# A change to a kernel

A Trainium2 kernel in raw Bass. Each change is traced through the code before it is run; then its result is given, and at the end why.

## The inputs

From the reference program:

~~~python
D_MODEL = 1024
BATCH = 1
SEQ = 256
DEPTH = 1
PLE_DIM = 256
EPS = 1e-6
RET_HEADS = 4
RET_DK = 128
RET_DV = 128
RET_CHUNK = 128
SWA_HEADS = 8
SWA_KV_HEADS = 2
SWA_GROUP = SWA_HEADS // SWA_KV_HEADS
SWA_HD = 64
WINDOW = 128
N_GROUPS = 4
EXPERTS_PER_GROUP = 8
N_EXPERTS = N_GROUPS * EXPERTS_PER_GROUP
EXPERT_FF = 256
TOP_K = 2
RET_QK = RET_HEADS * RET_DK
RET_V = RET_HEADS * RET_DV
SWA_Q = SWA_HEADS * SWA_HD
SWA_KV = SWA_KV_HEADS * SWA_HD
IN_SPLITS = (RET_QK, RET_QK, RET_V, RET_V, SWA_Q, SWA_KV, SWA_KV, D_MODEL, D_MODEL)
IN_WIDTH = sum(IN_SPLITS)
DEPTH_2 = 2
CTX_LEN = 256
GRID_W = 64
N_BRANCHES = 3
NA_HEADS = 8
NA_HEAD_DIM = 64
NA_WIDTH = NA_HEADS * NA_HEAD_DIM
NA_WIN_H = 8
NA_WIN_W = 16
GM_GROUPS = 4
GM_CHUNK = 128
GM_GROUP_DIM = 128
GM_WIDTH = GM_GROUPS * GM_GROUP_DIM
MLA_HEADS = 8
MLA_Q_RANK = 256
MLA_KV_RANK = 128
MLA_NOPE = 64
MLA_ROPE = 32
MLA_V = 64
MLA_QK = MLA_NOPE + MLA_ROPE
ROPE_AXIS_PAIRS = MLA_ROPE // 4
ROPE_THETA = 10000.0
def setup_inputs(seed=0):
    out = dict(first_inputs(seed))
    for name, value in second_inputs(seed + 1).items():
        if name != "x":
            out[name + "_2"] = value
    return out
def setup_inputs(seed=0):
    import zlib
    import numpy as np
    out = dict(_drawn_inputs(seed))
    spreads = {}
    factors = {'ret_gn_g': 3.67,
     'q_norm_g': 4.237,
     'k_norm_g': 4.325,
     'b_router_group': 3.081,
     'b_router_expert': 2.678,
     'ple_gate_norm_g': 8.0,
     'ple_norm_g': 6.32,
     'ctx_2': 3.168,
     'g_norm1_2': 8.0,
     'g_norm2_2': 5.313,
     'na_q_gain_2': 8.0,
     'na_k_gain_2': 8.0,
     'na_rpb_2': 43.308,
     'gm_ln_g_2': 8.0,
     'gm_ln_b_2': 8.0,
     'gm_b_s_2': 8.0,
     'mla_cq_gain_2': 8.0,
     'mla_ckv_gain_2': 8.0,
     'mla_w_uq_2': 2.936,
     'mla_q_gain_2': 8.0,
     'mla_k_gain_2': 8.0,
     'attn_sinks': 8.0}
    for name, (base, spread) in spreads.items():
        noise = np.random.default_rng([zlib.crc32(name.encode()), seed]).standard_normal(out[name].shape)
        drawn = base * np.exp(spread * noise) if base else spread * noise
        out[name] = jnp.asarray(drawn.astype(out[name].dtype))
    for name, factor in factors.items():
        out[name] = (out[name] * factor).astype(out[name].dtype)
    return out
~~~

## The kernel

This version passes the check below. Parts that the changes do not touch are left out, as marked.

~~~python
from contextlib import ExitStack
import numpy as np
import concourse.bass as bass
from concourse import mybir
F32 = mybir.dt.float32
F32R = mybir.dt.float32r
ALU = mybir.AluOpType
ACT = mybir.ActivationFunctionType
AX = mybir.AxisListType
P = 128
D = 1024
KD = D // P
S = 256
ST = S // P
# ... lines 15 to 18 left out
N_GROUPS, PER_GROUP, FF = 4, 8, 256
N_EXP = N_GROUPS * PER_GROUP
FT = FF // P
# ... lines 22 to 24 left out
MLA_H, MLA_QK, MLA_NOPE, MLA_ROPE, MLA_V = 8, 96, 64, 32, 64
# ... lines 26 to 40 left out
LC_G, LC_B, LC_WS, LC_BS, N_LC = 0, 512, 1024, 1536, 2048
RING = 3
SLOT = 2048
CHUNK = 1024
BUFS = 3
# ... lines 46 to 52 left out
MOD_TILES = 6 * KD
MOD_LATE = 14
MOD_EARLY = 2 * KD
# ... lines 56 to 69 stand in the diff
        self.block_at = {}
        self.block_end = {}
        self.tiles = []
# ... lines 73 to 158 left out
def norms_behind(l, name):
    first, n = {"q": (0, 4), "cq": (4, 2), "u": (6, 4 if l == 0 else 2)}[name]
# ... lines 161 to 165 left out
    at = lambda name, n=512: w[:, C1[name]:C1[name] + n]
# ... lines 167 to 198 left out
        at = lambda name, n=512: w[:, C2[name]:C2[name] + n]
# ... lines 200 to 238 left out
def program(nc, t, out):
    plan = make_plan(t)
    ctx = ExitStack()
    with ctx:
        def sb(name, shape, dtype=F32):
            return ctx.enter_context(nc.sbuf_tensor(name, shape, dtype))
        def views(name, shape, name_r, shape_r):
            place = ExitStack()
            whole = place.enter_context(nc.sbuf_tensor(name, shape, F32))
            place.close()
            return whole, sb(name_r, shape_r, F32R)
# ... lines 250 to 257 stand in the diff
        SQ = sb("SQ", [P, 2, 512])
        SCR, CR = views("SCR", [P, BUFS * 2 * CHUNK], "CR", [P, BUFS, 2, CHUNK])
        R = sb("R", [P, 2, 512])
        TMP = sb("TMP", [P, 2, 512])
        CST = sb("CST", [P, 3, P])
        VEC = sb("VEC", [P, N_VEC])
        LC = sb("LC", [P, N_LC])
        ROPE = sb("ROPE", [P, 2 * S + 2 * MLA_QK])
# ... lines 266 to 268 left out
        JUNK = sb("JUNK", [P, D])
        IDS = sb("IDS", [P, GROUPS_O], mybir.dt.int32)
# ... lines 271 to 290 left out
        PIN = cut(13568, 2, S)
# ... lines 292 to 302 left out
        SC = cut(14336, 2, D)
        ROWS = SQ[:, :, :].rearrange("p a (b n) -> p (a b) n", b=2)
        K0 = RET_H * 384 + SWA_H * 2 * P
        UPPER, SLOTS, LOCAL = BR[:, K0:K0 + P], BR[:, K0 + P:K0 + P + ROUNDS], BR[:, K0 + P + ROUNDS:K0 + P + ROUNDS + 1]
# ... lines 307 to 317 left out
        RX, at = {}, 0
        for name, n in (("logits", 36 * ST), ("equal", 8 * ST), ("best", ST), ("gmax", ST), ("m1", ST), ("m2", ST),
                        ("dist", ST), ("ratio", ST), ("gw", ST), ("s", ST), ("group", N_GROUPS * ST),
                        ("gsub", N_GROUPS * ST), ("gexp", N_GROUPS * ST), ("e8", 8 * ST), ("rest", 8 * ST),
                        ("first", 8 * ST), ("second", 8 * ST), ("in_group", 32 * ST)):
            RX[name] = TMP[:, 1, at:at + n]
            at += n
        PAST = RT[:, 608:608 + 32 * ENOUGH].rearrange("p (j e) -> p j e", j=ENOUGH)
        VALS, WSLOT = SM[:, 296:304].rearrange("p (v t) -> p v t", v=4), SM[:, 304:306]
# ... lines 327 to 332 stand in the diff
        PL = cut(0, KD, S)
        PLSQ = cut(2048, KD, S)
        loaded_in = sem("loaded_in")
# ... lines 336 to 351 left out
                                                 sem("probs_ready"))
        pt_ready, pt_copied, o_ready, o_stored = (sem("pt_ready"), sem("pt_copied"), sem("o_ready"),
# ... lines 354 to 361 stand in the diff
        masks_ready, ranks_ready, rows_ready, rows_copied, ids_ready = (
            sem("masks_ready"), sem("ranks_ready"), sem("rows_ready"), sem("rows_copied"), sem("overflow_ids_ready"))
        h_turned, h_copied = sem("h_turned"), sem("h_copied")
        gather_ready, gathered, slots_copied = sem("gather_ready"), sem("gathered"), sem("slots_copied")
# ... lines 366 to 378 left out
        mw_landed = [sem(f"w_mod_landed{i}") for i in range(2)]
# ... lines 380 to 383 left out
        def lens(l):
            T = 2 * S if l == 0 else S
            return dict(
# ... lines 387 to 389 left out
                MK=BR[:, :].rearrange("p (h n) -> p h n", h=MLA_H),
# ... lines 391 to 406 left out
        def chunk_views(i):
            b, k0, kn, c0, cn = plan.chunks[i]
            _, _, kt, cols = plan.blocks[b]
            src = ring[:, b % RING, 0:kt * cols].rearrange("p (k n) -> p k n", k=kt)[:, k0:k0 + kn, c0:c0 + cn]
            return [src] + [CR[:, i % BUFS, p, 0:kn * cn].rearrange("p (k n) -> p k n", k=kn) for p in range(2)]
# ... lines 412 to 429 stand in the diff
                eng.wait_ge(y_ready, 2 * b + 2)
            else:
# ... lines 432 to 440 stand in the diff
        def gathered_bank(g, dp):
            return PS[:, (3, 0, 1, 2)[dp], :] if g == 0 else XG
# ... lines 443 to 501 left out
        def _(sp):
            for dst, src in ((X[:, :, 0:S], t["xT"].rearrange("(k p) n -> p k n", p=P)),
                             (VEC[:, :], t["vec"]), (CST[:, :, :], t["cst"])):
                sp.dma_start(dst, src).then_inc(loaded_x, 16)
            def wait_used(n):
                kind, count = plan.block_end[plan.blocks[n][0]]
                sp.wait_ge(tile_ready if kind == "tile" else lo_done, count)
            def load_block(n, fresh=False):
                name, src, kt, cols = plan.blocks[n]
                if n >= RING and not fresh:
                    wait_used(n - RING)
                sp.dma_start(ring[:, n % RING, 0:kt * cols].rearrange("p (k n) -> p k n", k=kt),
                             src.rearrange("(k p) n -> p k n", p=P)).then_inc(landed[n % RING], 16)
            for n in range(RING):
# ... lines 516 to 523 stand in the diff
            after_router = plan.tile_at["router1"] + 1
            def load_expert_chunk(n):
                r, c = divmod(n, EXP_CHUNKS)
# ... lines 527 to 529 left out
                elif n < NW:
                    sp.wait_ge(tile_ready, after_router)
                    if n >= 4:
                        sp.wait_ge(h_turned, 2 * ST * (n - 3))
# ... lines 534 to 540 stand in the diff
            n0 = plan.n_before_moe
            for n in range(n0, plan.block_at["w_B0gv0"]):
                if n < n0 + RING:
                    wait_expert_used(sp, EXPERT_CHUNKS - NW + min(n % RING, 1))
                load_block(n, fresh=n < n0 + RING)
            sp.wait_ge(x_ready, 2 * KD)
            sp.dma_start(BR[:, :], t["na_bias"][0]).then_inc(bias_loaded, 16)
            for n in range(plan.block_at["w_B0gv0"], len(plan.blocks)):
                load_block(n)
            for k in range(0, KD, 2):
                sp.wait_ge(x_ready, X_UPDATES - KD + k + 2)
                sp.dma_start(out[k * P:k * P + 2 * P].rearrange("(k p) n -> p k n", p=P), X[:, k:k + 2, 0:S]
                             ).then_inc(stored, 16)
            sp.wait_ge(stored, 16 * KD // 2)
        @block.gpsimd
        def _(gp):
            def load_mod(l, n):
# ... lines 558 to 591 stand in the diff
                gp.dma_start(SCM[st], t["c_rows"][:, st * D:st * D + D]).then_inc(c_between, 16)
            gp.wait_ge(tile_ready, plan.tile_at["B0mix3"] + 1)
            for n in range(MOD_EARLY, MOD_TILES):
                load_mod(0, n)
            gp.wait_ge(tile_ready, plan.tile_at["B0out7"] + 1)
            gp.dma_start(BR[:, 2 * D:4 * D], t["c_rows"]).then_inc(c_again, 16)
            gp.wait_ge(mod_used, MOD_TILES)
            gp.dma_start(LC[:, :], t["lc"][1]).then_inc(lc_loaded, 16)
            for n in range(MOD_TILES):
                load_mod(1, n)
            gp.wait_ge(mod_used, 2 * MOD_TILES)
            gp.dma_start(BR[:, :], t["na_bias"][1]).then_inc(bias1_loaded, 16)
        @block.tensor
        def _(pe):
# ... lines 606 to 640 left out
            def fm3(tile, T, x=None):
                bank = open_tile(tile)
                W = split_weights()
# ... lines 644 to 649 left out
            def fm3_first(tiles, T):
                banks = [open_tile(tile) for tile in tiles]
                W = [split_weights() for _ in tiles]
# ... lines 653 to 659 left out
            def tm3(name, n, cols):
                banks = [open_tile(f"{name}{j}") for j in range(n)]
                for q in range(4):
                    W = split_weights()
# ... lines 664 to 673 left out
            def tm3_small(name, n, cols, bias=None):
                W = split_weights()
# ... lines 676 to 761 left out
            def merge(L, n, T):
                for b in range(n):
                    yh, yl = branch_parts(b, T)
                    for hf in range(2):
                        for j in range(4):
                            fm3(f"{L}gate{b}{hf}{j}", T)
                        for j in range(4):
                            bank = open_tile(f"{L}o{b}{hf}{j}")
                            if j % 2 == 0:
                                W = split_weights()
# ... lines 772 to 800 left out
                fm3(f"rk{j}", S)
            tm3("rv", ST, 512)
# ... lines 803 to 809 stand in the diff
                pe.matmul(bank[:, S:S + P], RK[:, hd, P:S], RQ[:, hd, P:S], start=True, stop=True
                          ).then_inc(tile_ready, 1)
# ... lines 812 to 836 left out
            W = split_weights()
# ... lines 838 to 847 left out
            for i in range(4 * ST):
                if i >= 2 * ST:
                    pe.wait_ge(h_copied, i - 2 * ST + 1)
                j, half = i // 2 % ST, i % 2
# ... lines 852 to 855 left out
                mm.then_inc(h_turned, 1)
# ... lines 857 to 866 left out
            def gather(g, dp):
# ... lines 868 to 880 left out
                mm.then_inc(gathered, 1)
            def gate_up(b):
                if b:
                    pe.wait_ge(hid_copied, b)
                for q in range(4):
# ... lines 886 to 898 stand in the diff
                for v in range(2):
                    for i in range(4):
# ... lines 901 to 904 left out
            def turn_hidden(b):
                pe.wait_ge(hid_done, b + 1)
                for f in range(FT):
                    mm = pe.transpose(GU[:, f * P:f * P + P], HID[:, b % 2, f * P:f * P + P], IDENT)
                mm.then_inc(hid_turned, 1)
            def down(b, half):
                if half == 0:
# ... lines 912 to 914 left out
                if b:
                    pe.wait_ge(y_lo, 2 * b - 1 + half)
                for f in range(FT):
# ... lines 918 to 930 stand in the diff
                pe.wait_ge(y_lo, 2 * b + 2)
                pe.wait_ge(scatter_ready, b + 1)
# ... lines 933 to 939 left out
            for b in range(ROUNDS):
# ... lines 941 to 954 left out
            W = weights("ple")
# ... lines 956 to 966 left out
            for l in range(2):
# ... lines 968 to 1021 left out
                for i in range(2 * MLA_H):
# ... lines 1023 to 1031 left out
                    src = b["MQ"][0:MLA_QK, i, 0:S] if i < MLA_H else b["MK"][0:MLA_QK, i - MLA_H, 0:S]
                    pe.matmul(bank[0:MLA_QK, 0:S], ROT, src, start=True, stop=True).then_inc(tile_ready, 1)
# ... lines 1034 to 1065 left out
        def _(act):
# ... lines 1067 to 1073 left out
            def step(ins):
                c["step"] += 1
                ins.then_inc(act_step, 1)
                act.wait_ge(act_step, c["step"])
            def split(name):
                while c["chunk"] < plan.split_by[plan.tile_at[name]]:
# ... lines 1080 to 1086 left out
                    src, hi, _ = chunk_views(i)
                    act.activation(hi, src, ACT.Copy).then_inc(hi_done, 1)
# ... lines 1089 to 1099 left out
            def norm_square(k, src, sq, x_tiles=None):
# ... lines 1101 to 1104 left out
                act.activation(sq(k), src(k), ACT.Square).then_inc(squares, 1)
# ... lines 1106 to 1110 left out
            def norm_high(T, shift=None, where=NS):
                for k in range(KD):
                    for st in range(T // S):
# ... lines 1114 to 1116 left out
                        if shift is None:
                            act.activation(HH[:, k, at], where[:, k, at], ACT.Copy).then_inc(norm_hi, 1)
# ... lines 1119 to 1121 left out
            def evacuate(name, dst, func=ACT.Copy, M=P, T=512):
                act.activation(dst, bank(name)[0:M, 0:T], func).then_inc(freed["act"], 1)
# ... lines 1124 to 1158 left out
            def merge(L, ys, Y, T):
# ... lines 1160 to 1164 left out
                for b in range(n):
                    for hf in range(2):
                        if L == "B0" and b == 0 and hf:
                            act.wait_ge(c_between, 32)
                            for st in range(2):
                                act.activation(SCM[st], SCM[st], ACT.Silu).then_inc(silu_between, 1)
# ... lines 1171 to 1187 left out
            norm("n_mix", KD, lambda k: X[:, k, 0:S], lambda k: NS[:, k, 0:S], S, 1.0 / D)
            norm_high(S)
            for j in range(4):
                evacuate(f"sq{j}", QK[:, j, :], T=S)
            for j in range(SWA_KV):
# ... lines 1193 to 1199 stand in the diff
            qk = QK.rearrange("p j n -> p (j n)")
            for j in range(4):
# ... lines 1202 to 1234 left out
            def turned(i):
                act.wait_ge(h_turned, i + 1)
# ... lines 1237 to 1250 left out
            def copy_slots(g, dp):
                act.wait_ge(gathered, 4 * g + dp + 1)
                act.activation(XS[:, g % 2, 2 * dp:2 * dp + 2, :].rearrange("p d n -> p (d n)"), gathered_bank(g, dp),
                               ACT.Copy).then_inc(slots_copied, 1)
            def y_high(b, half):
                act.wait_ge(y_ready, 2 * b + half + 1)
                act.activation(YHI[:, half * 512:half * 512 + 512], YB[half], ACT.Copy).then_inc(y_hi, 1)
            for dp in range(4):
                copy_slots(0, dp)
            for b in range(ROUNDS):
                nxt = b // 2 + 1
                wait_expert_used(act, EXP_CHUNKS * b + 3)
# ... lines 1263 to 1268 left out
                if 2 * nxt < ROUNDS:
                    copy_slots(nxt, 2 * (b % 2))
                y_high(b, 0)
                if 2 * nxt < ROUNDS:
                    copy_slots(nxt, 2 * (b % 2) + 1)
                y_high(b, 1)
            wait_expert_used(act, EXPERT_CHUNKS - 1)
            for j in range(8):
# ... lines 1277 to 1282 stand in the diff
            for j in range(8):
                if j == 2:
# ... lines 1285 to 1291 left out
                if j >= 2:
                    norm_square(j - 2, lambda k: X[:, k, :], lambda k: NS[:, k, :], lambda k: f"pleg{k}")
            for l in range(2):
# ... lines 1295 to 1333 left out
                act.activation(rs, rs, ACT.Exp, scale=-0.5).then_inc(gv_rstd, 1)
# ... lines 1335 to 1370 left out
                if l == 0:
                    act.wait_ge(c_again, 16)
                    act.activation(SC2, SC2, ACT.Silu).then_inc(silu_again, 1)
# ... lines 1374 to 1395 left out
        def _(dve):
# ... lines 1397 to 1404 left out
            def step(ins):
                c["step"] += 1
                ins.then_inc(dve_step, 1)
                dve.wait_ge(dve_step, c["step"])
            def split(name):
                while c["chunk"] < plan.split_by[plan.tile_at[name]]:
                    c["chunk"] += 1
                    dve.wait_ge(hi_done, c["chunk"])
                    src, hi, lo = chunk_views(c["chunk"] - 1)
                    dve.tensor_tensor(lo, src, hi, ALU.subtract).then_inc(lo_done, 1)
# ... lines 1415 to 1431 left out
            def norm(n, src, dst, T, gain, r=0):
                wait_rstd()
                for k in range(n):
                    dve.scalar_tensor_tensor(out=dst(k), in0=src(k), scalar=gain(k), in1=R[:, r, 0:T],
                                             op0=ALU.mult, op1=ALU.mult).then_inc(normed, 1)
                c["normed"] += n
            def norm_split(T, gain, shift=None, where=NS):
                wait_rstd()
                parts = [(st, k) for k in range(KD) for st in range(T // S)]
                def scale(st, k):
                    at = slice(st * S, st * S + S)
                    dve.scalar_tensor_tensor(out=where[:, k, at], in0=X[:, k, at], scalar=gain(st, k), in1=R[:, 0, at],
                                             op0=ALU.mult, op1=ALU.mult).then_inc(scaled, 1)
# ... lines 1445 to 1464 left out
            def attention(units):
                u0 = c["unit"]
                c["unit"] += len(units)
                def maxima(u):
# ... lines 1469 to 1472 left out
                    if x["sink"] is None:
                        dve.tensor_reduce(nm, s, AX.X, ALU.max, negate=True).then_inc(negmax, 1)
                        return
                    step(dve.tensor_reduce(m, s, AX.X, ALU.max))
                    dve.tensor_scalar(nm, m, x["sink"], -1.0, ALU.max, ALU.mult).then_inc(negmax, 1)
# ... lines 1478 to 1497 left out
            def merge(L, ys, Y, T):
# ... lines 1499 to 1504 left out
                for b in range(n):
# ... lines 1506 to 1515 left out
                    for hf in range(2):
# ... lines 1517 to 1521 left out
                        for j in range(4):
# ... lines 1523 to 1527 left out
                            dst = y if b == 0 else TMP[:, j % 2, 0:T]
                            dve.tensor_tensor(dst, SG[:, j, 0:T], ps, ALU.mult).then_inc(freed["dve"], 1)
# ... lines 1530 to 1544 left out
            def route():
# ... lines 1546 to 1572 left out
                first, second = tiles("first", PER_GROUP), tiles("second", PER_GROUP)
# ... lines 1574 to 1583 left out
                dve.tensor_tensor(BOTH, PICK[:, 0], PICK[:, 1], ALU.add).then_inc(masks_ready, 1)
# ... lines 1585 to 1593 left out
            def places():
# ... lines 1595 to 1609 left out
                step(dve.scalar_tensor_tensor(out=GAP, in0=GAP, scalar=float(LANE), in1=FAR, op0=ALU.mult, op1=ALU.add))
                rank = GU[:, 0:64].rearrange("p (t e) -> p t e", t=ST)
                def twice(x):
                    return x.rearrange("p (o e) -> p o e", o=1).broadcast_to([P, ST, N_EXP])
                step(dve.scalar_tensor_tensor(out=POS, in0=rank, scalar=LANE - 0.5, in1=twice(GAP), op0=ALU.is_gt,
                                              op1=ALU.mult))
                step(dve.tensor_tensor(PLACE, rank, twice(BASE), ALU.add))
                step(dve.tensor_tensor(POS, POS, PLACE, ALU.add))
                pos = POS.rearrange("p t (o e) -> p o t e", o=1).broadcast_to([P, 2, ST, N_EXP])
                step(dve.tensor_tensor(CHOSEN, PICK, pos, ALU.mult))
                step(dve.tensor_reduce(VALS[:, 0:2, :], CHOSEN, AX.X, ALU.add))
            def overflow_ids(upto):
                ends = upto.rearrange("p (o e) -> p o e", o=1).broadcast_to([P, GROUPS_O, N_EXP])
# ... lines 1623 to 1629 stand in the diff
                if g >= 2:
                    dve.wait_ge(gathered, 4 * (g - 2) + 4)
                for j in range(ST):
                    step(dve.tensor_scalar(TG, IOTA[:, g, :], VALS[:, 0, j:j + 1], None, ALU.is_equal))
                    ins = dve.scalar_tensor_tensor(out=GAT[:, g % 2, j, :], in0=IOTA[:, g, :], scalar=VALS[:, 1, j:j + 1],
                                                   in1=TG, op0=ALU.is_equal, op1=ALU.add)
# ... lines 1636 to 1638 left out
            def scatter_matrix(b):
# ... lines 1640 to 1650 left out
                dve.scalar_tensor_tensor(out=SCA[:, b % 2, :], in0=ROWS[:, 1, :], scalar=at, in1=TW[:, 1, :],
                                         op0=ALU.is_equal, op1=ALU.add).then_inc(scatter_ready, 1)
            steps = [[(n, st) for n in range(MOD_TILES) for st in range(2 if l == 0 or n < 2 * KD else 1)]
                     for l in range(2)]
            def modulate_next(l):
                if c["mod"][l] == len(steps[l]):
                    return
                n, st = steps[l][c["mod"][l]]
                early = l == 0 and n < MOD_EARLY
                c["mod"][l] += 1
                done = sum(c["mod"])
                if st == 0 and n == 0:
                    dve.wait_ge((silu_c, silu_again)[l], 1)
                if l == 0 and st == 0 and n == MOD_EARLY:
                    dve.wait_ge(silu_between, 2)
                if done > 1:
# ... lines 1667 to 1674 stand in the diff
                    dve.nop().then_inc(mod_used, 1)
            def modulation_bias(l, n0, n1):
                b0 = VEC_AT["bmod"][0] + MOD_TILES * l
                for st in range(2):
                    last = n1 if l == 0 or st == 0 else min(n1, 2 * KD)
# ... lines 1680 to 1685 stand in the diff
            split("n_mix")
            norm_split(S, lambda st, k: vec("mix_g", k))
            for j in range(4):
# ... lines 1689 to 1694 left out
            for i in range(3):
# ... lines 1696 to 1698 left out
                dve.scalar_tensor_tensor(out=x, in0=x, scalar=vec("qn_g" if i < 2 else "kn_g"), in1=R[:, 1 - i % 2, :],
                                         op0=ALU.mult, op1=ALU.mult).then_inc(hn_done, 1)
            c["hn"] = 3
            for name in four("rq") + four("rk") + ["rv0", "rv1"] + four("rg"):
# ... lines 1703 to 1709 stand in the diff
                if hd >= 2:
                    dve.wait_ge(tile_ready, plan.tile_at[f"ret_y{hd - 2}"] + 1)
                dve.tensor_tensor(RSM[:, hd % 2, :], BRET[:, hd, :], ps[:, 0:384], ALU.mult).then_inc(masked, 1)
# ... lines 1713 to 1715 left out
            for j in range(2):
                name = f"ret_mean{j}"
                at = slice(j * 512, j * 512 + 512)
                dve.scalar_tensor_tensor(out=yr[:, at], in0=bank(name), scalar=-1.0 / RET_D, in1=yr[:, at],
                                         op0=ALU.mult, op1=ALU.add).then_inc(freed["dve"], 1)
# ... lines 1721 to 1727 left out
            for hd in range(RET_H):
# ... lines 1729 to 1731 left out
                dve.scalar_tensor_tensor(out=YR[:, hd, :], in0=YR[:, hd, :], scalar=vec("ret_b", hd),
                                         in1=RG[:, hd, :], op0=ALU.add, op1=ALU.mult).then_inc(ret_done, 1)
            YA = BR[:, 0:KD * S].rearrange("p (k n) -> p k n", k=KD)
            merge("A", [YR, YS], YA, S)
            for j in range(KD):
                name = f"Aout{j}"
                dve.tensor_tensor(X[:, j, 0:S], X[:, j, 0:S], bank(name)[:, 0:S], ALU.add).then_inc(freed["dve"], 1)
# ... lines 1739 to 1755 left out
            def y_rest(b, half):
                dve.wait_ge(y_hi, 2 * b + half + 1)
                at = slice(half * 512, half * 512 + 512)
                dve.tensor_tensor(YLO[:, at], YB[half], YHI[:, at], ALU.subtract).then_inc(y_lo, 1)
            for b in range(ROUNDS):
                dve.wait_ge(silu_done, b + 1)
                dve.scalar_tensor_tensor(out=HID[:, b % 2, :], in0=HID[:, b % 2, :], scalar=WSLOT[:, b % 2:b % 2 + 1],
                                         in1=GU[:, S:2 * S], op0=ALU.mult, op1=ALU.mult).then_inc(hid_done, 1)
# ... lines 1764 to 1771 left out
            dve.wait_ge(scattered, ROUNDS)
            for d in range(KD):
                dve.tensor_tensor(X[:, d, 0:S], X[:, d, 0:S], acc(d), ALU.add).then_inc(x_ready, 1)
# ... lines 1775 to 1781 left out
            for j in range(KD):
                split(f"pleg{j}")
                dve.wait_ge(freed["act"], plan.freed[f"pleg{j}"][1])
                dve.tensor_tensor(TMP[:, j % 2, 0:S], SG[:, j % 4, 0:S], PL[:, j, :], ALU.mult).then_inc(gate_used, 1)
                dve.wait_ge(gate_used, j + 1)
                dve.tensor_tensor(X[:, j, 0:S], X[:, j, 0:S], TMP[:, j % 2, 0:S], ALU.add).then_inc(x_ready, 1)
# ... lines 1788 to 1793 left out
            def gains(l, n):
                g, tile = ((f"g1_{l}", 8), (f"g2_{l}", 32))[n]
                at = VEC_AT[g][0]
                for s in range(2 if n == 0 or l == 0 else 1):
                    step(dve.scalar_tensor_tensor(out=MA[:, n, s, :], in0=MOD[:, l, tile:tile + KD, s], scalar=1.0,
                                                  in1=VEC[:, at:at + KD], op0=ALU.add, op1=ALU.mult))
            assert c["mod"][0] == 2 * MOD_EARLY
# ... lines 1801 to 1806 stand in the diff
                def residual(name, j, tile, last=True):
                    for s in range(T // S):
                        at = slice(s * S, s * S + S)
                        ins = dve.scalar_tensor_tensor(out=X[:, j, at], in0=bank(name)[:, at],
                                                       scalar=MOD[:, l, tile + j, s:s + 1], in1=X[:, j, at],
                                                       op0=ALU.mult, op1=ALU.add)
# ... lines 1813 to 1872 left out
                for q_ in range(T // P):
                    u = b["U"][:, :, q_ * P:q_ * P + P]
                    ps = bank(f"{L}mix{q_}").rearrange("p (g n) -> p g n", g=GM_G)
                    dve.tensor_tensor(u, u, ps, ALU.mult).then_inc(freed["dve"], 1)
# ... lines 1877 to 1881 left out
                def scale(i):
# ... lines 1883 to 1889 left out
                    else:
                        dve.scalar_tensor_tensor(out=head(i), in0=bank(name)[0:MLA_QK, :], scalar=gain, in1=KRG,
                                                 op0=ALU.mult, op1=ALU.add).then_inc(freed["dve"], 1)
                def rotate(i):
# ... lines 1894 to 1897 left out
                    dve.tensor_tensor(tmp, SIN, bank(name)[0:MLA_QK, 0:S], ALU.mult).then_inc(freed["dve"], 1)
# ... lines 1899 to 1902 left out
                    dve.tensor_tensor(x[:, 0:Ti], x[:, 0:Ti], R[0:MLA_QK, i % 2, 0:Ti], ALU.mult).then_inc(ml_done, 1)
                dve.wait_ge(rope_key, l + 1)
                dve.tensor_scalar(KRG, KRB, vec(f"mk_{l}")[0:MLA_QK], None, ALU.mult).then_inc(rope_key_scaled, 1)
# ... lines 1906 to 1929 left out
                def up(g):
# ... lines 1931 to 1935 left out
                    for j in range(GT):
# ... lines 1937 to 1942 left out
                        dve.tensor_tensor(SQ[:, j % 2, 0:T], relu, relu, ALU.mult).then_inc(hid_sq, 1)
# ... lines 1944 to 1963 left out
                if l == 0:
                    dve.wait_ge(mod_step, sum(c["mod"]))
# ... lines 1966 to 1971 left out
def constants():
# ... lines 1973 to 1982 left out
    ret = np.concatenate([ret, ret[:, :, 0:P]], axis=2).reshape(P, -1)
    rel = j[:, None] + P - np.arange(2 * P)[None, :]
    slopes = np.exp2(-8.0 * np.arange(1, SWA_H + 1) / SWA_H)
    swa = np.where(((rel >= 0) & (rel < P))[:, None, :], -slopes[None, :, None] * rel[:, None, :], NEG)
# ... lines 1987 to 1993 stand in the diff
             rows(LANE * np.arange(1, ENOUGH + 1) + 0.5, P)]
    iota = rows(slots.T.reshape(-1), P).astype(f)
    mask1 = np.concatenate([ret, swa.reshape(P, -1), upper] + table, axis=1).astype(f)
    tok = np.arange(S)
    freqs = (f(10000.0) ** (-np.arange(8, dtype=f) / f(8))).astype(f)
    rope = np.zeros((P, 2 * S + 2 * MLA_QK), f)
    rope[:, 0:S] = 1.0
    for axis, place in enumerate((tok // GRID_W, tok % GRID_W)):
        ang = place.astype(f)[None, :] * freqs[:, None]
        for half in range(2):
            r = MLA_NOPE + 16 * axis + 8 * half
            rope[r:r + 8, 0:S] = np.cos(ang)
            rope[r:r + 8, S:2 * S] = np.sin(ang)
# ... lines 2007 to 2020 left out
def layout(i):
    f = np.float32
    i = {k: np.asarray(v) for k, v in i.items()}
    cst, mask1, iota, rope = constants()
# ... lines 2025 to 2037 left out
    vec.append(cols(i["b_mod_2"].reshape(-1)))
    ukv = i["mla_w_ukv_2"].reshape(2, P, MLA_H, MLA_NOPE + MLA_V)
    nope = np.concatenate([ukv[..., :MLA_NOPE], np.zeros((2, P, MLA_H, MLA_ROPE), f)], axis=3)
    ukv = np.concatenate([nope.reshape(2, P, -1), ukv[..., MLA_NOPE:].reshape(2, P, -1)], axis=2)
    lc = np.stack([np.concatenate([rows(i["gm_ln_g_2"][l], P), rows(i["gm_ln_b_2"][l], P),
                                   i["gm_w_s_2"][l].transpose(2, 0, 1).reshape(P, -1),
                                   rows(i["gm_b_s_2"][l], P)], axis=1) for l in range(2)])
# ... lines 2045 to 2050 stand in the diff
        w_in=i["w_in"][0],
        w_sk=np.concatenate([i["w_in"][0][:, C1["sk"] + 64 * (j // 2):C1["sk"] + 64 * (j // 2) + 64]
                             for j in range(4)], axis=1), w_ret_o=i["w_ret_o"][0], w_swa_o=i["w_swa_o"][0], w_out=i["w_out"][0],
        w_r=np.concatenate([i["w_router_group"][0], i["w_router_expert"][0]], axis=1),
        b_r=np.concatenate([i["b_router_group"][0], i["b_router_expert"][0]])[None],
        w_exp=w_exp, w_ple=i["w_ple"][0],
        w_ple_gate=i["w_ple_gate"][0],
        w_mod=i["w_mod_2"].transpose(0, 2, 1).reshape(2 * MOD_TILES, P, D),
# ... lines 2059 to 2073 left out
~~~

## The check

Each version is built for the chip and then run in the instruction-level simulator with its race detector on. The run must end, and the outputs must be finite and agree with the reference within bounds. A version can fail by a data race, a semaphore race, a deadlock, NaN or inf, wrong values, a read of memory that it has not written, or a refusal by the build. The simulator fills memory that was never written with NaN and refuses most reads of bytes that still belong to an earlier tile.

## Change 1, to the kernel above

~~~diff
--- before.py
+++ after.py
@@ -56,14 +56,17 @@
 LANE = 32
 LANES = P // LANE
 ROUNDS = 12
-FULL = 8
+TWO = (2, 5, 8, 11)
 GROUPS_O = 16
 ENOUGH = (S - 1) // LANE
 EXP_CHUNKS = 6
 NW = EXP_CHUNKS
 OW = 3
 def experts_of(r):
-    return list(range(3 * r, 3 * r + 3)) if r < FULL else list(range(FULL + 2 * r, FULL + 2 * r + 2))
+    first = 3 * r - sum(x < r for x in TWO)
+    return list(range(first, first + 2 + (r not in TWO)))
+def overflow_of(r):
+    return [ROUNDS + TWO.index(r), r] if r in TWO else [r]
 class Plan:
     def __init__(self):
         self.blocks = []
@@ -250,8 +253,8 @@
         def sem(name):
             return ctx.enter_context(nc.semaphore(name))
         X = sb("X", [P, KD, 2 * S])
-        HHF, HH = views("HHF", [P, 2 * SLOT], "HH", [P, KD, 2 * S])
-        HLF, HL = views("HLF", [P, 2 * SLOT], "HL", [P, KD, 2 * S])
+        HXW, HX = views("HXW", [P, 4 * SLOT], "HX", [P, 2, KD, 2 * S])
+        HHF, HLF, HH, HL = HXW[:, 0:2 * SLOT], HXW[:, 2 * SLOT:4 * SLOT], HX[:, 0, :, :], HX[:, 1, :, :]
         ring = sb("ring", [P, RING, SLOT])
         A, AR = views("A", [P, 16384], "AR", [P, 16384])
         BR = sb("BR", [P, 4096])
@@ -327,6 +330,7 @@
         BELOW = TMP[:, 1, :].rearrange("p (j e) -> p j e", j=GROUPS_O)
         COUNT = RT[:, 1008:1008 + GROUPS_O]
         MW = LC[:, :].rearrange("p (b n) -> p b n", b=2)
+        MW0 = [X[:, 4 * b:4 * b + 4, S:2 * S] for b in range(2)]
         MW2 = BR[:, 0:2 * D].rearrange("p (b n) -> p b n", b=2)
         SC2 = BR[:, 2 * D:4 * D].rearrange("p (s n) -> p s n", s=2)
         SCM = [x[:, :, :].rearrange("p a n -> p (a n)") for x in (SQ, R)]
@@ -354,8 +358,9 @@
                                                   sem("o_stored"))
         branch_hi, branch_split = sem("branch_high"), sem("branch_split")
         merged, merged_hi, merged_split = sem("merged"), sem("merged_high"), sem("merged_split")
-        over_landed = [sem(f"overflow_chunk_landed{i}") for i in range(OW)]
-        more_landed = [sem(f"more_overflow_landed{i}") for i in range(NW)]
+        over_landed = [sem(f"overflow_pair_landed{i}") for i in range(OW)]
+        more_landed = [sem(f"more_overflow_landed{i}") for i in range(NW // 2)]
+        loaded_ctx = sem("loaded_ctx")
         iota_loaded = sem("iota_loaded")
         moe_landed = [sem(f"expert_chunk_landed{i}") for i in range(NW)]
         moe_used = sem("expert_chunk_used")
@@ -412,18 +417,18 @@
         EXPERT_CHUNKS = EXP_CHUNKS * ROUNDS
         def expert_slot(n):
             c = n % NW
-            whole = (ring[:, :, :].rearrange("p a n -> p (a n)") if c < 2 else SCR[:, :] if c < 4 else
-                     HHF[:, :] if c == 4 else HLF[:, :])
-            at = 3 * CHUNK * (c % 2 if c < 4 else 0)
-            return whole[:, at:at + 3 * CHUNK].rearrange("p (e n) -> p e n", e=3)
-        def over_slot(n):
-            s = n % OW
-            if s < 2:
-                return BR[:, s * CHUNK:s * CHUNK + CHUNK]
-            return TMP[:, :, :].rearrange("p a n -> p (a n)")
-        def lane_weights(n):
-            W = expert_slot(n)
-            return [W[:, 0, :], W[:, 1, :], W[:, 2, :], over_slot(n)]
+            at = 3 * CHUNK * (c % 2)
+            return base_pair(n // 2)[:, at:at + 3 * CHUNK].rearrange("p (e n) -> p e n", e=3)
+        def base_pair(m):
+            return (ring[:, :, :].rearrange("p a n -> p (a n)"), SCR[:, :], HXW[:, 0:6 * CHUNK])[m % (NW // 2)]
+        def over_pair(m):
+            return (BR[:, 0:2 * CHUNK], LC[:, :], HXW[:, 6 * CHUNK:8 * CHUNK])[m % OW]
+        def base_lanes(n):
+            return slice(0, 3) if n // EXP_CHUNKS not in TWO else slice(1, 3) if n % 2 else slice(0, 2)
+        def lane_weights(n, at):
+            W, O = expert_slot(n), over_pair(n // 2)[:, n % 2 * CHUNK + at:n % 2 * CHUNK + at + 512]
+            order = (1, 2, 0) if n // EXP_CHUNKS in TWO and n % 2 else (0, 1, 2)
+            return [W[:, e, at:at + 512] for e in order] + [O]
         def wait_expert_used(eng, n):
             b, c = divmod(n, EXP_CHUNKS)
             if c == EXP_CHUNKS - 1:
@@ -432,9 +437,11 @@
                 eng.wait_ge(moe_used, (EXP_CHUNKS - 1) * b + c + 1)
         def wait_landed(eng, n):
             eng.wait_ge(moe_landed[n % NW], 16 * (n // NW + 1))
-            eng.wait_ge(over_landed[n % OW], 16 * (n // OW + 1))
-            if n // EXP_CHUNKS >= FULL:
-                eng.wait_ge(more_landed[n % NW], 16 * (n // NW - FULL + 1))
+            r, m = n // EXP_CHUNKS, n // 2
+            if n % 2 == 0:
+                eng.wait_ge(over_landed[m % OW], 16 * (m // OW + 1))
+                if r in TWO:
+                    eng.wait_ge(more_landed[m % (NW // 2)], 16 * (TWO.index(r) + 1))
         def acc(d):
             return PS[:, 4 + d // 2, (d % 2) * S:(d % 2) * S + S]
         GU, XG, YB = PS[:, 0, :], PS[:, 1, :], [PS[:, 2, :], PS[:, 3, :]]
@@ -516,8 +523,7 @@
                 load_block(n)
             for dst, src in ((BR[:, 0:t["mask1"].shape[1]], t["mask1"]), (SM[0:1, 256:256 + 36], t["b_r"]),
                              (A[:, 14336:14336 + 2 * D], t["c_rows"]),
-                             (X[:, :, S:2 * S], t["ctxT"].rearrange("(k p) n -> p k n", p=P)),
-                             (ROPE[:, :], t["rope"]), (PIN, t["pT"].rearrange("(k p) n -> p k n", p=P))):
+                                                          (ROPE[:, :], t["rope"]), (PIN, t["pT"].rearrange("(k p) n -> p k n", p=P))):
                 sp.dma_start(dst, src).then_inc(loaded_in, 16)
             for n in range(RING, plan.n_before_moe):
                 load_block(n)
@@ -534,7 +540,8 @@
                 else:
                     wait_expert_used(sp, n - NW)
                 e = experts_of(r)
-                sp.dma_start(expert_slot(n)[:, 0:len(e), :], t["w_exp"][e[0]:e[-1] + 1, c].rearrange("e p n -> p e n")
+                sp.dma_start(expert_slot(n)[:, base_lanes(n), :],
+                             t["w_exp"][e[0]:e[-1] + 1, c // 2, :, c % 2].rearrange("e p n -> p e n")
                              ).then_inc(moe_landed[n % NW], 16)
             for n in range(EXPERT_CHUNKS):
                 load_expert_chunk(n)
@@ -558,34 +565,40 @@
                 i = MOD_TILES * l + n
                 if n >= 2 and (l, n - 2) not in ((0, MOD_EARLY - 2), (0, MOD_EARLY - 1)):
                     gp.wait_ge(mod_used, i - 1)
-                gp.dma_start((MW, MW2)[l][:, n % 2, :], t["w_mod"][i]).then_inc(mw_landed[n % 2], 16)
-            rows_of = t["w_exp"].rearrange("e c p n -> (e c p) n")
-            def load_overflow(n, j, dst, landed_at):
+                early = l == 0 and n < MOD_EARLY
+                dst = MW0[n % 2] if early else (MW, MW2)[l][:, n % 2, :]
+                src = t["w_mod"][i].rearrange("p (k n) -> p k n", n=S) if early else t["w_mod"][i]
+                gp.dma_start(dst, src).then_inc(mw_landed[n % 2], 16)
+            rows_of = t["w_exp"].rearrange("e c p h n -> (e c p) (h n)")
+            def load_overflow(m, j, dst, landed_at):
                 gp.indirect_dma_start(
                     out=dst, out_offset=None, in_=rows_of,
                     in_offset=bass.IndirectOffsetOnAxis(ap=IDS[:, j:j + 1], axis=0),
-                    element_offset=(n % EXP_CHUNKS) * P * CHUNK,
-                    bounds_check=(N_EXP - 1) * EXP_CHUNKS * P + P - 1, oob_is_err=False).then_inc(landed_at, 16)
+                    element_offset=(m % (EXP_CHUNKS // 2)) * P * 2 * CHUNK,
+                    bounds_check=(N_EXP - 1) * EXP_CHUNKS // 2 * P + P - 1, oob_is_err=False).then_inc(landed_at, 16)
             def overflow():
                 gp.wait_ge(ids_ready, 1)
-                for n in range(EXPERT_CHUNKS):
-                    if n == 6 * EXP_CHUNKS:
-                        for m in range(MOD_LATE, MOD_EARLY):
-                            load_mod(0, m)
-                    r = n // EXP_CHUNKS
-                    if n == OW - 1:
-                        gp.wait_ge(gathered, 4)
-                    if n >= OW:
-                        wait_expert_used(gp, n - OW)
-                    load_overflow(n, r, over_slot(n), over_landed[n % OW])
-                    if r >= FULL:
-                        wait_expert_used(gp, n - NW)
-                        load_overflow(n, r + ROUNDS - FULL, expert_slot(n)[:, 2, :], more_landed[n % NW])
+                for m in range(EXPERT_CHUNKS // 2):
+                    if 2 * m == 6 * EXP_CHUNKS:
+                        for n in range(MOD_LATE, MOD_EARLY):
+                            load_mod(0, n)
+                    r = 2 * m // EXP_CHUNKS
+                    groups = overflow_of(r)
+                    if m == OW - 1:
+                        gp.wait_ge(h_turned, 4 * ST)
+                    if m >= OW:
+                        wait_expert_used(gp, 2 * (m - OW) + 1)
+                    load_overflow(m, groups[-1], over_pair(m), over_landed[m % OW])
+                    if r in TWO:
+                        load_overflow(m, groups[0], base_pair(m)[:, 2 * CHUNK:4 * CHUNK],
+                                      more_landed[m % (NW // 2)])
             gp.wait_ge(tile_ready, plan.tile_at["sq3"] + 1)
             for n in range(MOD_LATE):
                 load_mod(0, n)
             overflow()
+            wait_expert_used(gp, EXPERT_CHUNKS - 1)
             gp.wait_ge(mod_used, MOD_EARLY)
+            gp.dma_start(X[:, :, S:2 * S], t["ctxT"].rearrange("(k p) n -> p k n", p=P)).then_inc(loaded_ctx, 16)
             gp.dma_start(LC[:, :], t["lc"][0]).then_inc(lc_loaded, 16)
             gp.wait_ge(ml_done, 2 * MLA_H)
             for st in range(2):
@@ -803,7 +816,7 @@
             for j in range(4):
                 fm3(f"rg{j}", S)
             next_phase()
-            pe.wait_ge(loaded_in, 16 * 6)
+            pe.wait_ge(loaded_in, 16 * 5)
             def ret_scores(hd):
                 bank = open_tile(f"ret_s{hd}")
                 pe.matmul(bank[:, 0:S], RK[:, hd, 0:P], RQ[:, hd, :], start=True, stop=True)
@@ -886,13 +899,13 @@
                     pe.wait_ge(slots_copied, 4 * (b // 2) + max(q + 1, 2))
                     n = EXP_CHUNKS * b + q
                     wait_landed(pe, n)
-                    W = lane_weights(n)
                     for kk in range(2):
                         k = 2 * q + kk
+                        W = lane_weights(n, kk * 512)
                         for h in range(LANES):
                             at = (b % 2) * P + h * LANE
                             mm = pe.matmul(GU[h * LANE:h * LANE + LANE, :], XS[:, (b // 2) % 2, k, at:at + LANE],
-                                           W[h][:, kk * 512:kk * 512 + 512], start=(k == 0), stop=(k == KD - 1),
+                                           W[h], start=(k == 0), stop=(k == KD - 1),
                                            tile_position=(0, h * LANE))
                     mm.then_inc(moe_used, 1)
             def token_rows():
@@ -918,13 +931,13 @@
                     n = EXP_CHUNKS * b + 4 + f
                     if half == 0:
                         wait_landed(pe, n)
-                    W = lane_weights(n)
+                    W = lane_weights(n, half * 512)
                     if half and f == FT - 1:
                         mm.then_inc(moe_used, 1)
                     for h in range(LANES):
                         mm = pe.matmul(YB[half][h * LANE:h * LANE + LANE, :],
                                        HIDT[:, b % 2, f * P + h * LANE:f * P + h * LANE + LANE],
-                                       W[h][:, half * 512:half * 512 + 512], start=(f == 0), stop=(f == FT - 1),
+                                       W[h], start=(f == 0), stop=(f == FT - 1),
                                        tile_position=(0, h * LANE))
                 mm.then_inc(y_ready, 1)
             def scatter(b):
@@ -1193,7 +1206,7 @@
                 evacuate(f"sk{j}", QK[:, 4 + j, :], T=S)
             for j in range(ST):
                 evacuate(f"sv{j}", SV[:, j, :], T=P)
-            act.wait_ge(loaded_in, 16 * 6)
+            act.wait_ge(loaded_in, 16 * 5)
             act.activation(SC, SC, ACT.Silu).then_inc(silu_c, 1)
             ln_exp()
             act.wait_ge(freed["act"], plan.freed[f"sk{SWA_KV - 1}"][1])
@@ -1277,6 +1290,7 @@
                 evacuate(f"ple{j}", PL[:, j, :], T=S)
             norm("n_pleg", KD, lambda k: X[:, k, 0:S], lambda k: NS[:, k, 0:S], S, 1.0 / D, lambda k: "ple7")
             norm_high(S)
+            act.wait_ge(loaded_ctx, 16)
             act.wait_ge(freed["act"], plan.freed["ple7"][1])
             for k in range(KD):
                 act.activation(PLSQ[:, k, :], PL[:, k, :], ACT.Square).then_inc(squares, 1)
@@ -1623,7 +1637,7 @@
                 nth = NTH.rearrange("p (j o) -> p j o", o=1).broadcast_to([P, GROUPS_O, N_EXP])
                 step(dve.tensor_tensor(BELOW, ends, nth, ALU.is_le))
                 step(dve.tensor_reduce(COUNT, BELOW, AX.X, ALU.add))
-                dve.tensor_scalar(IDS[:, :], COUNT, float(EXP_CHUNKS * P), LOCAL, ALU.mult, ALU.add).then_inc(ids_ready, 1)
+                dve.tensor_scalar(IDS[:, :], COUNT, float(EXP_CHUNKS // 2 * P), LOCAL, ALU.mult, ALU.add).then_inc(ids_ready, 1)
             def gather_matrix(g):
                 if g:
                     dve.wait_ge(gather_ready, g)
@@ -1667,8 +1681,10 @@
                     dve.wait_ge(mod_step, done - 1)
                 if st == 0:
                     dve.wait_ge(mw_landed[n % 2], 16 * (MOD_TILES // 2 * l + n // 2 + 1))
-                dve.tensor_tensor_reduce(out=JUNK[:, :], in0=(MW, MW2)[l][:, n % 2, :], in1=SC2[:, st, :] if l else SC[:, st, :] if early else SCM[st], scale=1.0,
-                                         scalar=0.0, op0=ALU.mult, op1=ALU.add,
+                w, x, out = (MW, MW2)[l][:, n % 2, :], SC2[:, st, :] if l else SCM[st], JUNK[:, :]
+                if early:
+                    w, x, out = MW0[n % 2], *(a.rearrange("p (k n) -> p k n", n=S) for a in (SC[:, st, :], out))
+                dve.tensor_tensor_reduce(out=out, in0=w, in1=x, scale=1.0, scalar=0.0, op0=ALU.mult, op1=ALU.add,
                                          accum_out=MOD[:, l, n, st:st + 1]).then_inc(mod_step, 1)
                 if c["mod"][l] == len(steps[l]) or steps[l][c["mod"][l]][0] > n:
                     dve.wait_ge(mod_step, done)
@@ -1680,6 +1696,8 @@
                     if n0 < last:
                         step(dve.tensor_tensor(MOD[:, l, n0:last, st], MOD[:, l, n0:last, st],
                                                VEC[:, b0 + n0:b0 + last], ALU.add))
+            step(dve.memset(LC[:, :], 0.0))
+            step(dve.memset(HXW[:, 6 * CHUNK:8 * CHUNK], 0.0))
             dve.wait_ge(loaded_x, 48)
             for name, dim in (("qn_g", SWA_D), ("naq_0", NA_D), ("naq_1", NA_D), ("mq_0", MLA_QK), ("mq_1", MLA_QK)):
                 step(dve.tensor_scalar(vec(name), vec(name), dim ** -0.5, None, ALU.mult))
@@ -1703,7 +1721,7 @@
                 split(name)
                 modulate_next(0)
             next_phase()
-            dve.wait_ge(loaded_in, 16 * 6)
+            dve.wait_ge(loaded_in, 16 * 5)
             for hd in range(RET_H):
                 name = f"ret_s{hd}"
                 ps = bank(name)
@@ -1801,6 +1819,7 @@
             dve.wait_ge(mod_step, c["mod"][0])
             modulation_bias(0, 0, 2 * KD)
             gains(0, 0)
+            dve.wait_ge(loaded_ctx, 16)
             for l in range(2):
                 L, b = f"B{l}", lens(l)
                 T = b["T"]
@@ -1987,7 +2006,7 @@
     upper = j[:, None] < j[None, :]
     slots = np.zeros((P, ROUNDS))
     for r in range(ROUNDS):
-        groups = experts_of(r) + [N_EXP + r + ROUNDS - FULL] * (r >= FULL) + [N_EXP + r]
+        groups = experts_of(r) + [N_EXP + j for j in overflow_of(r)]
         slots[:, r] = (LANE * np.array(groups)[:, None] + np.arange(LANE)[None, :]).reshape(P)
     e = LANE * np.arange(N_EXP)
     table = [slots, j[:, None], rows(e, P), rows(LANE * N_EXP - LANE - e, P), rows(np.arange(GROUPS_O), P),
@@ -2045,6 +2064,7 @@
     gate_up = np.concatenate([i["w_exp_gate"][0], i["w_exp_up"][0]], axis=2).reshape(N_EXP, 4, 2, P, 2 * FF)
     gate_up = gate_up.transpose(0, 1, 3, 2, 4).reshape(N_EXP, 4, P, 4 * FF)
     w_exp = np.concatenate([gate_up, i["w_exp_down"][0].reshape(N_EXP, FT, P, D)], axis=1)
+    w_exp = w_exp.reshape(N_EXP, EXP_CHUNKS // 2, 2, P, CHUNK).transpose(0, 1, 3, 2, 4)
     return dict(
         xT=i["x"][0].T, ctxT=i["ctx_2"][0].T, pT=i["p"][0, 0].T, vec=np.concatenate(vec, axis=1), cst=cst,
         rope=rope, mask1=mask1, iota=iota, lc=lc, na_bias=np.stack([window_bias(i["na_rpb_2"][l]) for l in range(2)]),
~~~

### Trace

1. Hunks in order.
- Constants: `FULL` goes; `TWO = (2, 5, 8, 11)` rounds hold two base experts and two overflow groups.
- `HXW`/`HX` merge HHF, HLF, HH, HL into one tensor.
- `MW0` places early modulation weights in `X[:, :, S:2*S]`.
- Semaphores: `over_landed` (3), `more_landed` (3), new `loaded_ctx`.
- Slot functions: pairs of chunks; overflow pairs live in BR, LC and the HXW tail.
- `wait_landed` waits for overflow only on even n.
- sp: ctxT load leaves `loaded_in`, so 6 becomes 5 in three waits; the expert load uses the `e, c//2, p, c%2, n` layout.
- gpsimd: `load_mod` destination, pair gathers, ctxT load moved to after the experts.
- pe: `lane_weights(n, at)`.
- act/dve: `loaded_ctx` waits, the ids multiplier, early modulation views, two memsets.
- Host: slots table and w_exp layout.

2. Expert cover. r=0: first 0, experts 0-2. r=1: 3-5. r=2: first 6, two experts 6,7. r=3: 9-1=8, 8-10. r=5: 15-1=14, 14,15. r=8: 24-2=22, 22,23. r=11: 33-3=30, 30,31. All 32 appear once. Overflow: rounds 0..11 give groups 0..11, and TWO gives 12..15; 16 in total, equal to `GROUPS_O`.

3. Lane order. The slots table for r in TWO is experts e0, e1, then N_EXP+12+i, then N_EXP+r. `lane_weights`: for even n `base_lanes` is 0:2, and order (0,1,2) gives lane 2 at slot e=2. For odd n base lanes are 1:3 and order (1,2,0) gives lanes e0, e1, then e=0. The extra gather writes `base_pair(m)[:, 2*CHUNK:4*CHUNK]`. The even slot is 0..3·CHUNK, so its e=2 is 2C..3C; the odd slot starts at 3C, so its e=0 is 3C..4C. A row holds h=0 then h=1, so even chunk then odd chunk: consistent. Lane 3 is `groups[-1]` = r, matching the last entry.

4. Sizes. ring is 3·2048 = 6144 = 6·CHUNK; SCR is 3·2·1024 = 6144; HXW is 8192, of which 6144 is base and the tail 2048 overflow. BR is 4096 and LC is 2048. HX is 2·8·512 = 8192, equal to HXW. SBUF does not grow through these.

5. Gather addressing. `rows_of` has (e c p) rows of 2048 elements, c of 3. id = COUNT·(3·128)+LOCAL; element offset m%3·128·2048. Bounds 31·3·128+127: precedence `(N_EXP - 1) * EXP_CHUNKS // 2 * P` = 31·6//2 = 93, ·128. For COUNT = 32 the id is beyond the bound and the row is skipped, so the memory holds older contents. This is why LC and the HXW tail are zeroed. BR columns 0:2048 hold mask1 and then YA before. Base lanes e=2 in a TWO round: round 2's bytes hold older expert data from round 1, written. Finite data times zero slots gives zero.

6. Is the tail zeroed and kept finite? HXW 6C..8C = HX[:,1,4:8,:], i.e. HL k=4..7. With T=S, HL writes only columns 0:S, and columns S:2S keep the memset zeros. Memsets run at the DVE start with `step`, before HL writes on the same engine. LC: the memset precedes the gathers by the chain through `ids_ready`. LC's former early use as MW for n<MOD_EARLY is gone.

7. Does BR remain free of live data at the first gather, m=0? mask1 tables (UPPER, SLOTS, LOCAL) sit at K0 = RET_H·384+SWA_H·256 = 1536+2048 = 3584, outside 0..2047. YA uses BR 0:2048 for the merge; it is consumed before the router. The retention bias is earlier. This use was present as slots 0 and 1 of the old version. m=1 goes to LC, which only the memset touched. m=2 is the HXW tail, whose last readers are HL users: the router and the `h_turned` transposes. Wait is `h_turned, 4*ST` = 8.

8. Is h_turned 8 enough? Turns loop `for i in range(4 * ST)`: 8 increments, each by the transposes of HH/HL. The sp base load waits `h_turned, 2*ST*(n-3)`: n=4 waits 4, n=5 waits 8. So under the old mapping slot 4 was HHF (freed at 4) and slot 5 HLF (freed at 8).

9. Now slot 4 is HXW 0..3C and slot 5 is 3C..6C. HH is 0..4C and HL is 4C..8C. n=4 writes 0..3C within HH; whether the first four turns read all of HH depends on the turn order in the unprinted lines 852 to 855. `j, half = i // 2 % ST, i % 2`: i 0..3 covers both j and both halves, and i//4 selects the high or low part, so the wait of 4 plainly meant HH done. n=5 writes 3C..6C, HH's last quarter and half of HL, after wait 8. m=2 tail after 8. Each is covered, and the router itself waits `after_router`. Other PE readers of HH and HL before experts precede these transposes in the PE queue.

10. Overflow pair reuse. m≥3 waits `wait_expert_used(gp, 2*(m-3)+1)`. For m=3: n=1, moe_used 2, the odd chunk of pair 0. For m=5: n=5, the c==5 case (y_ready). OW=3 and NW/2=3, so base_pair(m) has the same predecessor. The first TWO round is r=2, m=6, so m≥OW always holds. Down chunks: chunk 4 counts after half 1's f=0; m=5 waits chunk 5, later in order.

11. Landed values. over_landed[m%3] gets one per m: 16·(m//3+1). more_landed: m=6 gives index 0, TWO.index(2)+1=1. m=15 gives r=5, 2. Correct. Only even n waits, but chunk q odd follows on the same engine; for down, n=4 then 5 are in order. Can increments of two gathers on one semaphore overlap? The next on the same index waits use of the previous, which followed its landing.

12. Do base loads and extra gathers overlap? Round 2, n=12: base writes lanes 0:2 of the even slot = 0..2C; n=13 writes 1:3 of the odd = 4C..6C; gather 2C..4C. Disjoint. DMA shape `e p n -> p e n` of `w_exp[e0:e1+1, c//2, :, c%2]` gives (e,p,n), lawful.

13. MW0 in X columns S:2S. Does anything read X's second half before ctx? Norm S uses 0:S. `expert` sums touch 0:S. `gate` code `norm_square(j-2, lambda k: X[:, k, :]...)` in the pleg loop squares all 512 columns, after `act.wait_ge(loaded_ctx,16)` on ACT: closed. DVE's early modulation reads X S:2S; ctxT waits `mod_used, MOD_EARLY`. Does a deadlock follow? Remaining early modulation steps must be issued before ACT/DVE need ctx.

14. Early steps: 16 tiles × 2 = 32. `assert c["mod"][0] == 2 * MOD_EARLY` stands at the end of the PLE section, so some `modulate_next` calls may sit within the pleg loop (lines 1788 to 1793 and others unprinted). The DVE loop `for j in range(KD): split("pleg{j}")... wait freed["act"]` depends on ACT past `loaded_ctx`. If early modulation steps came only after that, ACT would wait for ctx, ctx for mod_used 16, and DVE for ACT. The printed gpsimd order loads late tiles 14, 15 at m=18 (round 6), so steps are probably meant inside the ROUNDS loop, whose lines 1764 to 1771 are unprinted. In the old code ACT did not depend on these, so the author placing the wait before the pleg loop would need this; the printed lines do not show a breach.

15. Gpsimd order: load_mod(0,14) waits `mod_used` 13 (i-1); it is issued between round gathers, as before. The first 14 wait nothing special from `sq3`, and MW0 needs only that X's S:2S has no writer; the loaded_x DMA writes 0:S.

16. Does anything still use HHF, HLF or HH as whole tensors? They are now views of `HXW` and `HX`; the printed use `HH[:, k, at]` indexes three dims, lawful on the [P, KD, 2S] view.

17. Early modulation operand shapes: MW0[b] is [P,4,256] with row step 512; SC[:, st, :] and JUNK rearrange to [P,4,256]; 4·256 = 1024 = D. DMA source splits in the same k order. All operands are fp32 in SBUF and start at partition 0, as the Trainium skill's VectorE page advises for two SBUF inputs.

18. `loaded_in` now counts mask1, b_r, c_rows, rope, pT: five DMAs, 80. All three printed waits became 80, so none can hang on the lost increment.

19. End-of-experts reuse. After round 11 (a TWO round) the sp block loads use ring: slot 0 (0..2C) waits chunk 66, whose base lanes are 0..2C; slots 1 and 2 wait chunk 67, covering the gathered 2C..4C and the odd base. HH/HL writers: ACT's `wait_expert_used(act, EXPERT_CHUNKS - 1)` precedes `norm_high`. LC's lc load follows the new `wait_expert_used(gp, EXPERT_CHUNKS - 1)`, needed because LC now holds overflow weights. BR's na_bias load waits on `x_ready` 2·KD, after all rounds.

20. Host layout: reshape (32,3,2,128,1024), transpose (0,1,3,2,4) gives [e, pair, p, h, n]; `[e, c//2, :, c%2]` returns chunk c. Right.

21. Weighing. No fault was found in the printed lines. The riskiest new access is the gather into the HXW tail over HL, closed by `gp.wait_ge(h_turned, 4 * ST)` with `dve.memset(HXW[:, 6 * CHUNK:8 * CHUNK], 0.0)` for skipped rows. The residual risk is the ACT `loaded_ctx` wait against unprinted placement of the last early modulation steps. The forecast is a pass.

Verdict before the run: it passes the check (chance of passing: 77 in 100).

### Result

The version passed the check. It also gave the right result on a Trainium2 chip.

## Why change 1 passed

A near version produced NaN or inf:

~~~text
NonfiniteError: HXW has 32768 nan elements, 50%
~~~

From that version to this one:

~~~diff
--- before.py
+++ after.py
@@ -1698,4 +1698,5 @@
                                                VEC[:, b0 + n0:b0 + last], ALU.add))
             step(dve.memset(LC[:, :], 0.0))
+            step(dve.memset(HXW[:, 6 * CHUNK:8 * CHUNK], 0.0))
             dve.wait_ge(loaded_x, 48)
             for name, dim in (("qn_g", SWA_D), ("naq_0", NA_D), ("naq_1", NA_D), ("mq_0", MLA_QK), ("mq_1", MLA_QK)):
~~~

The place most easily broken is an overflow gather that moves no rows. In `overflow_ids`, a group with no expert gets COUNT 32, so its row number is at least 32·3·128 = 12288. The bound is 93·128+127 = 12031, and with `oob_is_err=False` those rows are skipped. `over_pair` then still holds its old bytes, and `gate_up` or `down` multiplies them as the fourth lane. The slots are zero there, but zero times NaN is NaN.

`over_pair(2)` is `HXW[:, 6 * CHUNK:8 * CHUNK]`, the HL part for k = 4 to 7. The earlier S-wide norm writes only columns 0:S of each 512, so columns S:2S were never written. One lane operand is [128, 512] and covers exactly one such k. Its unwritten half is 128·256 = 32768 elements, 50%, the numbers in the message.

The near version differs only by lacking `step(dve.memset(HXW[:, 6 * CHUNK:8 * CHUNK], 0.0))`, which writes those columns before anything else uses the buffer. `step(dve.memset(LC[:, :], 0.0))` stood in both. The message names HXW but no instruction; the likely reader is the `down` matmul of round 0, after gather m = 2. The deciding rule, memory that was never written is filled with NaN, comes from the check; the skip comes from the code.

The trace in hindsight. Steps 5 and 6 decided it: skipped rows leave old contents, and "columns S:2S keep the memset zeros". The near version's run confirms that path.

Step 15 is false in "The first 14 wait nothing special": `gp.wait_ge(mod_used, i - 1)` holds for n = 2 to 13, so twelve of the fourteen wait, for 1 to 12. Step 9 is false in "the router itself waits `after_router`": the printed wait is `sp.wait_ge(tile_ready, after_router)`, by which the base load waits for the router.

Step 9 guessed the turn order, and which half `i//4` selects, from left-out lines. Step 14 left open where the last early modulation steps are issued. The passing run settles both for the simulator's check, the second as no deadlock; the right result on the chip is one further run. No second fault was named.

To carry over. When a bounds-checked gather that may skip every row is given a new destination, check that each byte its matmul reads was written earlier, including columns that the buffer's former use left untouched, even if the other operand is zero there.
